# A change to a kernel

A Trainium2 kernel in raw Bass. Each change is traced through the code before it is run; then its result is given, and at the end why.

## The inputs

From the reference program:

~~~python
D_MODEL = 1024
BATCH = 1
SEQ = 512
DEPTH = 2
CHUNK = 64
D_FF = 2816
SSD_WIDTH = D_MODEL // 2
SSD_HEAD_DIM = 64
SSD_HEADS = SSD_WIDTH // SSD_HEAD_DIM
SSD_GROUPS = 2
SSD_STATE = 64
SSD_CONV = 4
SSD_CONV_DIM = SSD_WIDTH + 2 * SSD_GROUPS * SSD_STATE
HG_WIDTH = D_MODEL - SSD_WIDTH
HG_HEADS = 8
HG_VAL_HEAD = HG_WIDTH // HG_HEADS
HG_KEY_HEAD = 64
HG_KEY_DIM = HG_HEADS * HG_KEY_HEAD
HG_CHUNK = 16
D_MIX = SSD_WIDTH + HG_WIDTH
D_PROJ = SSD_WIDTH + SSD_CONV_DIM + SSD_HEADS + 2 * HG_KEY_DIM + 2 * HG_WIDTH
NORM_EPS = 1e-6
kernel_name = "hymba_ssd_hgrn2_macaron_trunk"
_drawn_inputs = setup_inputs
def setup_inputs(seed: int = 0) -> dict:
    key = jax.random.key(seed)
    ks = jax.random.split(key, 24)
    f32 = jnp.float32
    def nrm(k, shape, fan_in):
        return jax.random.normal(k, shape, f32) * (fan_in ** -0.5)
    def gain(k, shape):
        return 1.0 + 0.05 * jax.random.normal(k, shape, f32)
    u = jax.random.uniform(ks[11], (DEPTH, SSD_HEADS), f32)
    dt0 = jnp.exp(u * (jnp.log(0.1) - jnp.log(0.001)) + jnp.log(0.001))
    dt_bias = dt0 + jnp.log(-jnp.expm1(-dt0))
    return {
        "x": jax.random.normal(ks[0], (BATCH, SEQ, D_MODEL), f32),
        "ffn1_norm": gain(ks[1], (DEPTH, D_MODEL)),
        "ffn1_w_gate": nrm(ks[2], (DEPTH, D_MODEL, D_FF), D_MODEL),
        "ffn1_w_up": nrm(ks[3], (DEPTH, D_MODEL, D_FF), D_MODEL),
        "ffn1_w_down": nrm(ks[4], (DEPTH, D_FF, D_MODEL), D_FF),
        "mix_norm": gain(ks[5], (DEPTH, D_MODEL)),
        "w_in": nrm(ks[6], (DEPTH, D_MODEL, D_PROJ), D_MODEL),
        "ssd_conv_w": nrm(ks[7], (DEPTH, SSD_CONV, SSD_CONV_DIM), SSD_CONV),
        "ssd_conv_b": 0.02 * jax.random.normal(ks[8], (DEPTH, SSD_CONV_DIM), f32),
        "ssd_dt_bias": dt_bias,
        "ssd_a_log": jnp.log(jax.random.uniform(ks[9], (DEPTH, SSD_HEADS), f32, 1.0, 16.0)),
        "ssd_d": gain(ks[10], (DEPTH, SSD_HEADS)),
        "ssd_norm_w": gain(ks[12], (DEPTH, SSD_WIDTH)),
        "hg_lb_logits": 0.5 * jax.random.normal(ks[13], (DEPTH, HG_KEY_DIM), f32),
        "hg_norm_w": gain(ks[14], (DEPTH, HG_VAL_HEAD)),
        "w_out": nrm(ks[15], (DEPTH, D_MIX, D_MODEL), D_MIX),
        "ffn2_norm": gain(ks[16], (DEPTH, D_MODEL)),
        "ffn2_w_gate": nrm(ks[17], (DEPTH, D_MODEL, D_FF), D_MODEL),
        "ffn2_w_up": nrm(ks[18], (DEPTH, D_MODEL, D_FF), D_MODEL),
        "ffn2_w_down": nrm(ks[19], (DEPTH, D_FF, D_MODEL), D_FF),
        "final_norm": gain(ks[20], (D_MODEL,)),
    }
def setup_inputs(seed=0):
    import zlib
    import numpy as np
    out = dict(_drawn_inputs(seed))
    spreads = {}
    factors = {'ssd_conv_b': 2.851}
    for name, (base, spread) in spreads.items():
        noise = np.random.default_rng([zlib.crc32(name.encode()), seed]).standard_normal(out[name].shape)
        drawn = base * np.exp(spread * noise) if base else spread * noise
        out[name] = __import__('jax').numpy.asarray(drawn.astype(out[name].dtype))
    for name, factor in factors.items():
        out[name] = (out[name] * factor).astype(out[name].dtype)
    return out
~~~

## The kernel

This version passes the check below. Parts that the changes do not touch are left out, as marked.

~~~python
import numpy as np
import concourse.bass as bass
from concourse import mybir
from concourse.alu_op_type import AluOpType as ALU
from contextlib import ExitStack
F32 = mybir.dt.float32
F32R = mybir.dt.float32r
I32 = mybir.dt.int32
ACT = mybir.ActivationFunctionType
AX = mybir.AxisListType
P = 128
DEPTH = 2
T = 512
TC = T // P
# ... lines 15 to 22 left out
CH = 16
CT = P // CH
CREF = CH // 2 - 1
# ... lines 26 to 31 left out
PLAIN = 4
# ... lines 33 to 63 left out
AT = {kp: n for n, kp in enumerate(PROJ)}
TURNS = [None, AT["B", 0], AT["C", 0], AT["g", 0]]
SCORES = [AT["q", 1], AT["q", 2], AT["q", 3], AT["xs", 0]]
# ... lines 67 to 109 left out
    def __init__(self, sem, per=0, before=0, credit=0):
        self.sem, self.per, self.first = sem, per, before + credit + 1
# ... lines 112 to 115 left out
        self.eng, self.sem, self.base, self.n = eng, sem, 0, 0
# ... lines 117 to 121 left out
def trunk_kernel(nc, x_cols, cols, first_norm, logits, lead, up1, dn1, mix, dt_in, up2, dn2, out):
    ctx = ExitStack()
    with ctx:
# ... lines 125 to 218 left out
        e1 = [put(f"e1_{i}", [P, T], kib) for i, kib in enumerate((12, 50))]
        e2 = [put(f"e2_{i}", [P, T], kib) for i, kib in enumerate((14, 52))]
        e4 = [put(f"e4_{i}", [P, T], kib) for i, kib in enumerate((16, 54))]
        kdt = put("kdt", [P, TC, P], 20)
        w1 = [put(f"w1_{i}", [P, T], kib) for i, kib in enumerate((18, 56))]
        w2 = [place("w2_0", [P, T], 21.25), put("w2_1", [P, T], 58)]
# ... lines 225 to 227 left out
        e3 = [put(f"e3_{i}", [P, T], kib) for i, kib in enumerate((42, 60))]
        inv = (e1[1], e2[1], e4[1], w1[1])
# ... lines 230 to 306 left out
        g_out = ev("g_out", 2 * PLAIN, credit=2)
        u_out = ev("u_out", 2 * PLAIN, credit=2)
# ... lines 309 to 364 left out
        score = ev("score", 2 * NP)
# ... lines 366 to 463 left out
        def _(pool):
# ... lines 465 to 475 left out
            made(pool.memset(keep16[:, 0:T:CH], 0.0), 7)
# ... lines 477 to 499 left out
                def index(u):
                    return UNITS * c + u - PLAIN
# ... lines 502 to 569 left out
        def _(act):
# ... lines 571 to 602 left out
            with act.Fori(0, DEPTH) as l:
# ... lines 604 to 611 left out
                def ffn(c, wb, k0, gain0):
                    def index(u):
                        return UNITS * c + u - PLAIN
# ... lines 615 to 621 left out
                    def plain_silu(j):
                        act.wait_ge(g_out.sem, g_out.upto(l, PLAIN * c + j))
# ... lines 624 to 641 left out
                    def slot_hi(u, i):
# ... lines 643 to 646 left out
                        elif i == A22:
                            loaded_block(b + 1)
                            src = quarter(b + 1, 1)
                        elif i == S3:
# ... lines 651 to 712 left out
                    for part, (j0, j1) in enumerate(PARTS):
# ... lines 714 to 741 left out
                        for m in range(KD):
# ... lines 743 to 747 left out
                            elif part == 0:
# ... lines 749 to 759 left out
                def ready(e, k=0):
                    act.wait_ge(e.sem, e.upto(l, k))
# ... lines 762 to 780 left out
                def hg_exps(p):
                    ready(dist, 2 * p)
                    do(hexp, e2[p % 2][:], e1[p % 2][:], ACT.Exp, scale=-1.0)
                    do(hexp, e1[p % 2][:], e1[p % 2][:], ACT.Exp)
                    do(hexp, e3[p % 2][:], b[:, p, :], ACT.Exp)
                    ready(dist, 2 * p + 1)
                    do(hexp, e4[p % 2][:], e4[p % 2][:], ACT.Exp)
# ... lines 788 to 842 left out
                def chunk_decays():
                    def ends(j0, j1, step=1):
                        return b[:].rearrange("p a (c j i) -> p (a c) j i", j=CT, i=CH)[:, :, j0:j1:step, CH - 1]
# ... lines 846 to 856 left out
                for n, (kind, pr) in enumerate(PROJ):
# ... lines 858 to 912 left out
                    if n == AT["g", 0]:
# ... lines 914 to 918 left out
                        ready(score, 5)
# ... lines 920 to 965 left out
        def _(dve):
# ... lines 967 to 1017 left out
            for e, n in ((g_out, 2), (u_out, 2), (proj_out, 3), (x_tile, 2), (tanh_used, 2)):
# ... lines 1019 to 1027 left out
            def first_sum(m):
# ... lines 1029 to 1031 left out
                elif m:
# ... lines 1033 to 1049 left out
            with dve.Fori(0, DEPTH) as l:
# ... lines 1051 to 1056 left out
                def ready(e, k=0):
                    dve.wait_ge(e.sem, e.upto(l, k))
# ... lines 1059 to 1081 left out
                def ffn(c, wb, k0, gain0):
                    def index(u):
                        return UNITS * c + u - PLAIN
# ... lines 1085 to 1107 left out
                    def plain_gate(j):
                        ready(blk, wb + 2 * j)
                        made(g_out, tt(plain_g[c][:, j, :], bank(j % 2), r[:], ALU.mult))
                    def plain_up(j):
                        ready(blk, wb + 2 * j + 1)
                        made(u_out, tt(plain_u[c][:, j, :], bank(2 + j % 2), r[:], ALU.mult))
                    def plain_hidden(j):
                        ready(u_out, PLAIN * c + j)
# ... lines 1116 to 1129 left out
                    def make_sum(u, n):
# ... lines 1131 to 1139 left out
                        elif n == 1:
# ... lines 1141 to 1270 left out
                def evac(n):
# ... lines 1272 to 1276 left out
                    elif kind in ("B", "C", "xs"):
# ... lines 1278 to 1344 left out
                def by_chunks(ap):
                    return ap.rearrange("p (c i) -> p c i", i=CH)
                def hg_dist_first(p):
                    if p >= 2:
                        ready(score, 2 * p - 3)
                    ready(f_sum, p)
                    bb = by_chunks(b[:, p, :])
                    made(dist, tt(by_chunks(e1[p % 2][:]), bb,
                                  bb[:, :, CREF:CREF + 1].to_broadcast([P, T // CH, CH]), ALU.subtract))
                def hg_dist_end(p):
                    bb = by_chunks(b[:, p, :])
                    made(dist, tt(by_chunks(e4[p % 2][:]),
                                  bb[:, :, CH - 1:CH].to_broadcast([P, T // CH, CH]), bb, ALU.subtract))
                def hg_k(p):
                    ready(hexp, 4 * p)
                    made(key_mul, stt(e2[p % 2][:], km[:, p, :], col(OLB + p), e2[p % 2][:], ALU.mult, ALU.mult))
                    ready(hexp, 4 * p + 3)
                    made(key_mul, stt(e4[p % 2][:], km[:, p, :], col(OLB + p), e4[p % 2][:], ALU.mult, ALU.mult))
# ... lines 1363 to 1365 left out
                def hg_q(p):
                    ready(tanh_used, TANHS.index(("q", p)))
                    ready(hexp, 4 * p + 1)
                    made(query_mul, tt(e1[p % 2][:], g2[:, 1, :], e1[p % 2][:], ALU.mult))
                    ready(hexp, 4 * p + 2)
                    made(query_mul, tt(e3[p % 2][:], g2[:, 1, :], e3[p % 2][:], ALU.mult))
# ... lines 1372 to 1383 left out
                def by_chunk(ap, j=CT):
                    return ap.rearrange("p (c j i) -> p c j i", j=j, i=CH)
                def times(p, dst, src, table, cs, js, j=CT):
# ... lines 1387 to 1390 left out
                    made(level, tt(by_chunk(dst, j)[:, cs, js, :], by_chunk(src, j)[:, cs, js, :],
                                   f.unsqueeze(3).to_broadcast([*f.shape, CH]), ALU.mult))
                def key_levels(p):
# ... lines 1394 to 1396 left out
                    times(p, ks[:], e4[p % 2][:], to_k, slice(0, TC - 1), slice(0, CT))
                    times(p, w1[p % 2][:], e4[p % 2][:], f1[0], slice(0, TC), slice(0, CT // 2))
                    times(p, w2[p % 2][:], e4[p % 2][:], f2, slice(0, 2 * TC), slice(0, 2), 4)
                def query_levels(p):
# ... lines 1401 to 1403 left out
                    times(p, w1[p % 2][:], e3[p % 2][:], f1[1], slice(0, TC), slice(CT // 2, CT))
                    times(p, w2[p % 2][:], e3[p % 2][:], f2, slice(0, 2 * TC), slice(2, 4), 4)
                    times(p, qs[:, p % 2, :], e3[p % 2][:], to_q, slice(1, TC), slice(0, CT))
                def hg_mask(p):
                    if p >= 2:
                        ready(o_done, p - 2)
                    for h in range(2):
                        ready(score, 2 * p + h)
# ... lines 1412 to 1657 left out
        def _(pe):
# ... lines 1659 to 1683 left out
                last.then_inc(e.sem, 1)
            def norm_spreads(l, ph):
                pe.wait_ge(norm_rms.sem, norm_rms.upto(l, ph))
                spread(norm_spread, bank(NORM), rt)
            def h_tile(k, c=1):
                return hhi[c][:, k, :], hlo[c][:, k, :]
            for l in range(DEPTH):
                def ready(e, k=0):
                    pe.wait_ge(e.sem, e.upto(l, k))
                def norm_steps(ph, n, k):
                    if n == 0 and k in (0, KD - 1):
                        ready(x_low, KD * ph - KD + (KD - 2 if k == 0 else KD - 1))
                    if (n, k) == (0, 5):
                        norm_turns(l, ph)
                    if (n, k) == (1, 3):
                        norm_spreads(l, ph)
                def ffn(c, wb):
                    ph = 2 * c
                    def index(u):
                        return UNITS * c + u - PLAIN
                    def begin(b):
                        j, kind = b // 2, b % 2
                        free = (g_out, u_out)[kind]
                        ready(free, PLAIN * c + j - 2)
                        ready(split, wb + b)
                    def begin_lead(q):
                        jj, kind = q // 2, q % 2
                        free = (g_out, u_out)[kind]
                        ready(free, PLAIN * c + jj - 2)
                        pe.wait_ge(lead_split.sem, q + 1)
                        pe.wait_ge(split.sem, l * (W + q + 1) + 1)
                    def tile_products(q, k):
                        return products(bank(2 * (q % 2) + q // 2), q, k, h_tile(k, c), k == 0, k == KD - 1)
                    turns_at, spreads_at = (25, 30) if (l, c) == (0, 0) else (8, 15) if c else (6, 13)
                    def up_staggered():
                        taken = 0
                        for step in range(KD + NS - 1):
                            for q in range(NS):
                                k = step - q
                                if k == 0:
                                    if c == 0:
                                        begin_lead(q)
                                    else:
                                        begin(q)
                                        if q in (1, 2):
                                            ready(x_tile, KD + MIXED.index(3 - q))
                                if c == 0 and k == KD // 2:
                                    ready(split, wb + q)
                                if q == 0 and k < KD:
                                    ready(x_low, KD * ph - KD + k)
                                if 0 <= k < KD:
                                    last = tile_products(q, k)
                                    taken += 1
                                    if k == KD - 1:
                                        last.then_inc(blk.sem, 1)
                                    if taken == turns_at:
                                        norm_turns(l, ph)
                                    if taken == spreads_at:
                                        norm_spreads(l, ph)
                    def up(b):
                        begin(b)
                        for k in range(KD):
                            last = tile_products(b % NS, k)
                        last.then_inc(blk.sem, 1)
                    def half_product(u, i, dst, start):
                        cols = slice(MOVES[i] * HT, MOVES[i] * HT + HT)
                        wh, wl = slot(whi, i), slot(wlo, i)
                        for k in range(KH):
                            s = slice(k * P, k * P + P)
                            mm(bank(dst)[:, 0:HT], wh[:, s], thi[c][:, k, cols], start=start and k == 0, stop=False,
                               skip_group_check=True)
                            mm(bank(dst)[:, 0:HT], wh[:, s], tlo[c][:, k, cols], start=False, stop=False,
                               skip_group_check=True)
                            last = mm(bank(dst)[:, 0:HT], wl[:, s], thi[c][:, k, cols], start=False, stop=k == KH - 1,
                                      skip_group_check=True)
                        last.then_inc((unit_done if i < S3 else blk).sem, 1)
                    def unit(u, before):
                        q, z, y = unit_banks(u)
                        v, b = index(u), wb + up_block(u)
                        ready(slot_low_pool, 2 * v)
# ... lines 1764 to 1771 stand in the diff
                        half_product(u, A11, q, True)
# ... lines 1773 to 1779 stand in the diff
                        ready(unit_copied, 3 * v)
                        half_product(u, S2, q, False)
                        ready(slot_low_dve, 3 * v + 2)
# ... lines 1783 to 1789 stand in the diff
                        ready(unit_copied, 3 * v + 2)
                        half_product(u, S3, q, False)
                    def unit_end(u):
                        ready(split, wb + up_block(u) + 1)
                        ready(unit_out, 3 * index(u) + 2)
                        half_product(u, A22, unit_banks(u)[0], False)
                    def down(part, m, before):
                        j0, j1 = PARTS[part]
                        if part == 0 and m >= 2:
                            ready(x_part, KD * c + m - 2)
                        if part == 1:
                            if m < 2:
                                ready(x_part, KD * c + KD - 2 + m)
                            else:
                                ready(x_tile, KD * ph + m - 2)
                        for i, (k0, k1) in enumerate(PIECES[part]):
                            w = wb + down_block(part, m, i)
                            ready(split, w)
                            for j in range(k0, k1):
                                if m == 0 and j < PLAIN:
                                    ready(plain_low, PLAIN * c + j)
                                elif m == 0:
                                    ready(hid_low, index(j))
                                last = products(bank(DOWN + m % 2), w % NS, j - k0,
                                                (hid_hi_tile(c, j), hid_lo_tile(c, j)), j == j0, j == j1 - 1)
                                if j == j0 + 1 and before is not None:
                                    unit_end(before)
                            last.then_inc(blk.sem, 1)
                    up_staggered()
                    for b in range(NS, 2 * PLAIN):
                        up(b)
                    for part, (j0, j1) in enumerate(PARTS):
                        u0 = max(j0, PLAIN)
                        for u in range(u0, j1):
                            unit(u, u - 1 if u > u0 else None)
                        for m in range(KD):
                            down(part, m, j1 - 1 if m == 0 else None)
                ffn(0, 0)
                def cols_of(c):
                    return slice(c * P, (c + 1) * P)
                def values(i, w):
                    q = w % NS
                    for c in range(TC):
                        for kk in range(2):
                            k = 2 * i + kk
                            rows = slice(kk * T, kk * T + T)
                            mm(bank(4 + c), hhi[1][:, k, cols_of(c)], whi[:, q, rows], start=k == 0, stop=False)
                            mm(bank(4 + c), hlo[1][:, k, cols_of(c)], whi[:, q, rows], start=False, stop=False)
                            last = mm(bank(4 + c), hhi[1][:, k, cols_of(c)], wlo[:, q, rows],
                                      start=False, stop=k == KD - 1)
                    last.then_inc(blk.sem, 1)
                def dt_products():
                    ready(dt_w)
                    for k in range(KD):
                        g = 32 * (k % 4)
                        last = mm(bank(7)[g:g + 32, :], wg[:, k, :], x[:, k, :], start=k < 4, stop=k >= 4)
                    last.then_inc(dt_raw.sem, 1)
                def dt_select():
                    ready(dt_copied)
                    for c in range(TC):
                        last = pe.transpose(bank(3)[:, cols_of(c)], dtq[:, cols_of(c)], ident[:])
                    last.then_inc(dt_tokens.sem, 1)
                def dt_cumulate():
                    ready(dt_made)
                    mm(bank(3)[:, TC * 8:2 * TC * 8], causal[:], dts[:, 1].rearrange("p c h -> p (c h)"),
                       start=True, stop=True).then_inc(dt_sums.sem, 1)
                def chunk_ends():
                    ready(dt_tok)
                    mm(bank(3)[:, 2 * TC * 8:3 * TC * 8], ident[:, P - 1:P].to_broadcast([P, P]),
                       dts[:, 1].rearrange("p c h -> p (c h)"), start=True, stop=True).then_inc(last_sums.sem, 1)
                def sums_turn():
                    ready(to_end)
                    for c in range(TC):
                        last = pe.transpose(bank(3)[:, cols_of(c)], ahl[:, c, :].bitcast(F32), ident[:])
                    last.then_inc(acb_turned.sem, 1)
                def b_turn():
                    ready(tanh_used, TANHS.index(("cv", "B")))
                    for c in range(TC):
                        last = pe.transpose(bank(4)[:, cols_of(c)], bf[:, cols_of(c)], ident[:])
                    last.then_inc(b_turned.sem, 1)
                def cb_products():
                    ready(tanh_used, TANHS.index(("cv", "C")))
                    ready(score_masked, 5)
                    for c in range(TC):
                        for g in range(2):
                            gg = slice(HALF * g, HALF * g + HALF)
                            last = mm(bank(5 + g)[:, cols_of(c)], bf[gg, cols_of(c)], cf[gg, cols_of(c)],
                                      start=True, stop=True)
                            if c == TC - 1:
                                last.then_inc(cb.sem, 1)
                def hg_turn(p):
                    ready(level, 6 * p)
                    if p:
                        ready(state, p - 1)
                    else:
                        ready(acb_split)
                    for c in range(TC - 1):
                        last = pe.transpose(bank(3)[:, cols_of(c)], ks[:, cols_of(c)], ident[:])
                    last.then_inc(turned.sem, 1)
                def hg_scores_ready(p):
                    ready(level, 6 * p + 4)
                    if p == 0:
                        ready(v_tok, TC - 1)
                    elif p < 3:
# ... lines 1894 to 1923 stand in the diff
                    ready(kd_tok, p)
                    for c in range(TC - 1):
                        for h in range(2):
                            hh = slice(HALF * h, HALF * h + HALF)
                            last = mm(bank(3)[hh, HALF * c:HALF * c + HALF], kdt[:, c, hh], value(p, c, h),
                                      start=True, stop=True)
                    last.then_inc(contrib.sem, 1)
                def hg_outs(p):
                    hg_outs_inside(p)
                    hg_outs_before(p)
                def hg_outs_inside(p):
                    ready(score_masked, 2 * p + 1)
                    if p:
                        ready(o_out, 2 * p - 1)
                    for c in range(TC):
                        for h in range(2):
                            hh = slice(HALF * h, HALF * h + HALF)
                            mm(bank(7)[hh, cols_of(c)], value(p, c, h), sm[:, p % 2, h, cols_of(c)],
                               start=c == 0, stop=False, skip_group_check=True)
                def hg_outs_before_ready(p):
                    ready(state, p)
                    ready(level, 6 * p + 5)
                def hg_outs_before(p):
                    for c in range(1, TC):
                        for h in range(2):
                            hh = slice(HALF * h, HALF * h + HALF)
                            last = mm(bank(7)[hh, cols_of(c)], hs[hh, c - 1, :], qs[hh, p % 2, cols_of(c)],
                                      start=False, stop=c == TC - 1, skip_group_check=True)
                    last.then_inc(o_done.sem, 1)
                def ssd_turn(p):
                    ready(tanh_used, TANHS.index(("cv", p)))
                    ready(dt_tok)
                    if p == 0:
                        ready(state, NP - 1)
                        ready(score_masked, 2 * NP - 1)
                        ready(acb_split)
                        ready(to_end)
                    elif p in (2, 3):
                        ready(head_used, p - 2)
                    if p:
                        ready(xde_made, p - 1)
                        ready(seg, TC * 2 * p - 1)
                    for c in range(TC):
                        last = pe.transpose(bank(3)[:, cols_of(c)], xs[:, p % 2, cols_of(c)], ident[:])
                    last.then_inc(x_tok.sem, 1)
                    for h in range(2):
                        k = 2 * p + h
                        mm(bank(4 + h), pick2[:, k:k + 1].to_broadcast([P, P]), acbs[:],
                           start=True, stop=True).then_inc(sums.sem, 1)
                def ssd_contribs(p):
                    gg = slice(HALF * (p // 2), HALF * (p // 2) + HALF)
                    ready(xde_made, p)
                    if p:
                        ready(s_state, p - 1)
                    if p == 1:
                        ready(head_rows)
                    if p == 3:
                        ready(group_norm, 0)
                    for c in range(TC - 1):
                        for h in range(2):
                            hh = slice(HALF * h, HALF * h + HALF)
                            last = mm(bank(6)[hh, HALF * c:HALF * c + HALF], bt[:, c, gg], xde[:, c, hh],
                                      start=True, stop=True)
                    last.then_inc(s_contrib.sem, 1)
                def ssd_outs(p):
                    ready(s_state, p)
                    ready(lm_made, 2 * p + 1)
                    if p == 0:
                        ready(head_split)
                    elif p < 3:
                        ready(y_gated, p - 1)
                    else:
                        ready(ssd_y, 1)
                    for c in range(TC):
                        for h in range(2):
                            hh = slice(HALF * h, HALF * h + HALF)
                            mm(bank(7)[hh, cols_of(c)], xdt[:, c, hh], lm[:, h, cols_of(c)],
                               start=c == 0, stop=False, skip_group_check=True)
                    for c in range(1, TC):
                        for h in range(2):
                            hh = slice(HALF * h, HALF * h + HALF)
                            last = mm(bank(7)[hh, cols_of(c)], st[hh, c, :], cx[hh, cols_of(c)],
                                      start=False, stop=c == TC - 1, skip_group_check=True)
                    last.then_inc(y_done.sem, 1)
                def head_sums():
                    ready(o_out, 2 * NP - 1)
                    for p in range(NP):
                        last = mm(bank(7)[32 * p:32 * p + 8, :], headsum[:, 8 * p:8 * p + 8], km[:, p, :],
                                  start=True, stop=True)
                    last.then_inc(head_raw.sem, 1)
                def head_select():
                    ready(head_copied)
                    for c in range(TC):
                        last = pe.transpose(bank(7)[:, cols_of(c)], hsq[:, cols_of(c)], ident[:])
                    last.then_inc(head_sum.sem, 1)
                def head_turn():
                    ready(head_split)
                    ready(s_state, 0)
                    for c in range(TC):
                        last = pe.transpose(bank(6)[:, cols_of(c)], ahl[:, c, :].bitcast(F32), ident[:])
                    last.then_inc(head_turned.sem, 1)
                def head_spreads(p, bk):
                    ready(head_rows)
                    ready(hpick_made)
                    ready(xde_made, min(p + 1, 3))
                    ready(xdt_made, min(p + 1, 3))
                    ready(seg, TC * 2 * (min(p + 1, 3) + 1) - 1)
                    mm(bank(bk), hpick[:, 2 * p:2 * p + 2, :].rearrange("r h m -> r (h m)"), hrow[:],
                       start=True, stop=True).then_inc(head_spread.sem, 1)
                def group_sums(g):
                    ready(y_added, g)
                    ready(s_state, g + 2)
                    for c in range(TC):
                        if g == 0:
                            last = pe.transpose(bank(6)[:, cols_of(c)], sqb[:, cols_of(c)], ident[:])
                        else:
                            last = mm(bank(6)[:, c:c + 1], sqb[:, cols_of(c)], ones[:, 0:1], start=True, stop=True)
                    last.then_inc(group_sum.sem, 1)
                def group_spreads(g):
                    ready(group_norm, g)
                    ready(y_gated, 2 + g)
                    spread(group_spread, bank(7), rg)
                for i, (n, k0, k1) in enumerate(PBLOCKS):
                    w = MIX0 + i
                    ready(split, w)
                    if n < 0:
                        values(k0 // 2, w)
                        if k0 == 0:
                            chunk_ends()
                        if k0 == 4:
                            sums_turn()
                        if k1 == KD:
                            hg_turn(0)
                        continue
                    if k0 == 0:
                        ready(proj_out, n - 3)
                    for k in range(k0, k1):
                        norm_steps(1, n, k)
                        if k == KD - 1 and n in SCORES:
                            hg_scores_ready(SCORES.index(n))
                        if k == KD - 1 and n in OUTS:
                            hg_outs_before_ready(OUTS.index(n))
                        if k == KD - 1 and n == AT["g", 0]:
                            ready(b_tok)
                        if k == 3 and n == AT["xs", 1]:
                            head_select()
# ... lines 2070 to 2081 stand in the diff
                        hg_turn(TURNS.index(n))
                    if n == AT["C", 0]:
                        b_turn()
                    if n == AT["g", 0]:
                        cb_products()
                    if n == AT["f", 0]:
                        dt_products()
                    if n == AT["f", 1]:
                        dt_select()
                    if n == AT["f", 3]:
                        dt_cumulate()
                    if n == 18:
                        group_sums(0)
                    if n in (14, 16, 18, 20):
                        ssd_outs((n - 14) // 2)
                    if n in (12, 14, 16, 18):
                        ssd_turn((n - 12) // 2)
                    if n in (13, 15, 17, 19):
                        ssd_contribs((n - 13) // 2)
                    if n == AT["z", 0]:
                        head_sums()
                    if n == 15:
                        head_spreads(0, 3)
                    if n == 17:
                        head_spreads(1, 3)
                    if n == 19:
                        head_spreads(2, 3)
                        head_spreads(3, 4)
                        group_spreads(0)
                SOON, LATE = (0, 1, 4, 5, 6), (7, 2, 3)
                def out_products(m, ks):
                    w = OUT0 + m
                    for k in ks:
                        if m == 0:
                            if k < NP:
                                ready(ssd_low, k)
                            else:
                                ready(hg_low, k - NP)
                        moving = ((shi[:, k, :], slo[:, k, :]) if k < NP
                                  else (ohi[:, k - NP, :], olo[k - NP][:]))
                        last = products(bank(MIXED[m]), w % NS, k, moving, k == SOON[0], k == LATE[-1])
                    return last
                ready(head_used, 3)
                for m in range(4):
                    ready(split, OUT0 + m)
                    if m >= 2:
                        ready(proj_out, NPROJ - 2)
                    out_products(m, SOON)
                    if m == 0:
                        group_sums(1)
                    if m == 2:
                        group_spreads(1)
                for m in range(4):
                    out_products(m, LATE).then_inc(blk.sem, 1)
                for m in range(4, KD):
                    ready(split, OUT0 + m)
                    if m < 6:
                        ready(x_tile, KD + m - 4)
                    out_products(m, SOON)
                    out_products(m, LATE).then_inc(blk.sem, 1)
                ffn(1, FFN2)
            def turn(i, tiles):
                half, c = OUT_PIECES[i]
                for m in tiles:
                    j = m - half * (KD // 2)
                    last = mm(bank(OUT_BANKS[i])[:, j * P:(j + 1) * P], x[:, m, c * P:(c + 1) * P], gain_diag(m),
                              start=True, stop=True)
                return last
            FRONT, BACK = range(KD // 2), range(KD // 2, KD)
            pe.wait_ge(diag.sem, diag.upto(DEPTH - 1, 0))
            pe.wait_ge(x_tile.sem, x_tile.upto(DEPTH - 1, 3 * KD - 2))
            for c in range(2):
                turn(c, FRONT).then_inc(out_turned.sem, 1)
            turn(TC, BACK[:-1])
            norm_products(DEPTH, 0)
            turn(TC, BACK[-1:]).then_inc(out_turned.sem, 1)
            turn(TC + 1, BACK).then_inc(out_turned.sem, 1)
            turn(2, FRONT).then_inc(out_turned.sem, 1)
            turn(TC + 2, BACK).then_inc(out_turned.sem, 1)
            turn(3, FRONT).then_inc(out_turned.sem, 1)
# ... lines 2162 to 2214 left out
~~~

## The check

Each version is built for the chip and then run in the instruction-level simulator with its race detector on. The run must end, and the outputs must be finite and agree with the reference within bounds. A version can fail by a data race, a semaphore race, a deadlock, NaN or inf, wrong values, a read of memory that it has not written, or a refusal by the build. The simulator fills memory that was never written with NaN and refuses most reads of bytes that still belong to an earlier tile.

## Change 1, to the kernel above

~~~diff
--- before.py
+++ after.py
@@ -1764,8 +1764,9 @@
                         if u == PLAIN:
                             ready(terms_low_dve, KH * c + KH - 1)
                             ready(terms_low_pool, KH * c + KH - 1)
-                        if u < PLAIN + 2:
-                            ready(g_out, PLAIN * c + PLAIN - 1)
+                        if u == PLAIN:
+                            ready(g_out, PLAIN * c + PLAIN - 2)
+                        elif u == PLAIN + 1:
                             ready(u_out, PLAIN * c + PLAIN - 1)
                         else:
                             ready(hid, index(u - 2))
@@ -1773,7 +1774,9 @@
                         if before is not None:
                             unit_end(before)
                         ready(slot_low_dve, 3 * v)
-                        if u >= PLAIN + 2:
+                        if u == PLAIN:
+                            ready(g_out, PLAIN * c + PLAIN - 1)
+                        elif u >= PLAIN + 2:
                             ready(unit_out, 3 * (v - 2))
                         half_product(u, S1, z, True)
                         ready(slot_low_dve, 3 * v + 1)
@@ -1783,7 +1786,9 @@
                         ready(unit_copied, 3 * v + 1)
                         half_product(u, S4, z, False)
                         ready(slot_low_pool, 2 * v + 1)
-                        if u >= PLAIN + 2:
+                        if u == PLAIN:
+                            ready(u_out, PLAIN * c + PLAIN - 2)
+                        elif u >= PLAIN + 2:
                             ready(unit_out, 3 * (v - 2) + 1)
                         half_product(u, A12, y, True)
                         ready(split, b)
@@ -1894,30 +1899,26 @@
                         ready(score_masked, 2 * p - 1)
                     else:
                         ready(cb_copied, 1)
-                def hg_scores(p):
+                def hg_scores(p, c):
                     def scores(c, h, s0, t0, n, keys, queries):
                         c0 = c * P
                         hh = slice(HALF * h, HALF * h + HALF)
                         return mm(bank(5 + h)[s0:s0 + n, c0 + t0:c0 + t0 + n],
                                   keys[p % 2][hh, c0 + s0:c0 + s0 + n], queries[p % 2][hh, c0 + t0:c0 + t0 + n],
                                   start=True, stop=True)
-                    for c in range(TC):
-                        for s0 in range(0, P, 2 * CH):
-                            for h in range(2):
-                                scores(c, h, s0, s0, 2 * CH, e2, e1)
-                    for c in range(TC):
-                        for s0 in range(0, P, 2 * CH):
-                            for h in range(2):
-                                scores(c, h, s0, s0 + CH, CH, e4, e3)
-                    for c in range(TC):
-                        for s0 in range(0, P, 4 * CH):
-                            for h in range(2):
-                                scores(c, h, s0, s0 + 2 * CH, 2 * CH, w2, w2)
-                    for c in range(TC):
+                    for s0 in range(0, P, 2 * CH):
                         for h in range(2):
-                            last = scores(c, h, 0, 4 * CH, 4 * CH, w1, w1)
-                            if c == TC - 1:
-                                last.then_inc(score.sem, 1)
+                            scores(c, h, s0, s0, 2 * CH, e2, e1)
+                    for s0 in range(0, P, 2 * CH):
+                        for h in range(2):
+                            scores(c, h, s0, s0 + CH, CH, e4, e3)
+                    for s0 in range(0, P, 4 * CH):
+                        for h in range(2):
+                            scores(c, h, s0, s0 + 2 * CH, 2 * CH, w2, w2)
+                    for h in range(2):
+                        last = scores(c, h, 0, 4 * CH, 4 * CH, w1, w1)
+                        if c == TC - 1:
+                            last.then_inc(score.sem, 1)
                 def value(p, c, h):
                     return vt[:, c, P * p + HALF * h:P * p + HALF * h + HALF]
                 def hg_contribs(p):
@@ -2070,12 +2071,15 @@
                         if k == 5 and n == AT["z", 1]:
                             head_turn()
                         last = products(bank(n % 3), w % NS, k - k0, h_tile(k), k == 0, k == KD - 1)
+                        if n - 1 in SCORES and k < TC - 1:
+                            hg_scores(SCORES.index(n - 1), k + 1)
+                            if k == TC - 2:
+                                hg_contribs(SCORES.index(n - 1))
                     last.then_inc(blk.sem, 1)
                     if k1 < KD:
                         continue
                     if n in SCORES:
-                        hg_scores(SCORES.index(n))
-                        hg_contribs(SCORES.index(n))
+                        hg_scores(SCORES.index(n), 0)
                     if n in OUTS:
                         hg_outs(OUTS.index(n))
                     if n in TURNS:
~~~

### Trace

1. The hunks in order.
- Hunk 1 (`unit`, before A11): for u = 4 the wait on `g_out` 3 and `u_out` 3 becomes `g_out` 2. For u = 5 only `u_out` 3 stays.
- Hunk 2 (before S1, bank z): u = 4 gains `g_out` 3.
- Hunk 3 (before A12, bank y): u = 4 gains `u_out` 2.
- Hunk 4: `hg_scores(p, c)` issues one chunk. Banks 5 and 6, operands e1 to e4, w1, w2 and semaphore `score` are touched.
- Hunk 5: chunks 1 to 3 go after products k = 0, 1, 2 of projection n+1, and `hg_contribs` (bank 3, `contrib`) follows chunk 3. Chunk 0 stays after projection n.

2. Plain banks. `tile_products` uses `bank(2 * (q % 2) + q // 2)`: b = 4 (gate 2) is bank 0, b = 5 (up 2) is bank 2, b = 6 (gate 3) is bank 1, b = 7 (up 3) is bank 3. `plain_gate` reads `bank(j % 2)` and `plain_up` reads `bank(2 + j % 2)`, which agrees. So `g_out` 2 frees bank 0, `g_out` 3 bank 1, `u_out` 2 bank 2 and `u_out` 3 bank 3.

3. Does unit 4 use q, z, y = 0, 1, 2 and unit 5 start at 3? `unit_banks` is left out. The waits for u >= 6 free q by `hid`, z by `unit_out` 3(v-2) and y by 3(v-2)+1, so units alternate over two sets of three banks. The two `DOWN` banks then complete eight. The new waits fit set 0-1-2 for unit 4 and a second set that starts at 3 for unit 5, but this map is inferred, so some doubt remains.

4. Later writes within unit 4: S2 and S3 go to q and S4 to z, each after the first product into that bank, so they inherit the wait. A22 for unit 4 goes through `unit_end` to q. Unit 5 waits for `u_out` 3 before A11. `plain_gate(3)` was already met by unit 4's S1 wait, and PE handles its waits in program order. Nothing of the plain part is unguarded under the map of step 3.

5. Can the thinner waits expose an operand? `terms_low_dve`, `terms_low_pool`, `slot_low_*` and `split` waits stay, and they cover the terms and weight slots. The removed waits named only the evacuations of plain banks. The new ones are weaker or later on the same PE stream, so they add no cycle: before, the stronger set stood ahead of A11.

6. Scores order. Blocks overlap only within one c: e2/e1 writes rows s0..s0+31, columns s0..s0+31; e4/e3 then overwrites rows s0..s0+15, columns s0+16..s0+31. For s0 = 32, c = 1, the first block covers columns 160..191 and the second 176..191. The new order keeps e2/e1, e4/e3, w2, w1 in each c. All have `start=True, stop=True`, so they overwrite whatever `has_written` says; the Trainium skill (PSUM) says `first_mm` clears bits, not data.

7. Does clearing bits in banks 5, 6 or 3 hurt the open product group? That group sits in `bank(n % 3)`, banks 0 to 2. The zero region is one bank, so it is untouched. Head h always writes bank 5 + h, so row tiles of different heads do not share a bank, as before.

8. Increment counts. `hg_scores(p, 0)` gives none; c = 3 gives one per head at k = 2 (k + 1 = 3 = TC - 1). Total is 2 per p, 8 per layer, matching `ev("score", 2 * NP)`. The Trainium skill (TensorE) states that MATMULs complete in program order, so head 0's increment follows all writes to bank 5. `contrib` has one increment per p.

9. Python names. The inner functions have their own `last`, so the loop's `last.then_inc(blk.sem, 1)` still attaches to a product of projection n+1. Inner `scores(c, ...)` shadows c with the same value. The value blocks `continue` before the loop, and v_tok 3 is awaited before chunk 0 of p = 0, so they come earlier than the scores. k < 3 occurs once per projection whatever the piece boundary.

10. Operand readiness. `hg_scores_ready` stands at k = 7 of projection n and waits level 6p+4. `key_levels` gives 6p..6p+2 and `query_levels` 6p+3, 6p+4 for w1, w2, so all score operands exist; e1 to e4 were made earlier by DVE with completed increments.

11. Are e and w slots rewritten while chunks 1 to 3 are pending? `hg_dist_first(p)` waits `ready(score, 2 * p - 3)`, the second head of p - 2, before writing e1; the exps follow `dist`, and the levels follow those. For p = 2 that is score index 1, incremented after chunk 3 of p = 0. ACT's reuse near g0 carries `ready(score, 5)`. A delayed score delays these writers rather than racing them.

12. Bank 3 between the two halves. `hg_turn(p)` waits state p-1, and `hg_contribs(p)` waits `kd_tok` p. The next turn stands in `TURNS`, after the loop of its own projection. If B directly follows q 1, contribs(0) at k = 2 precedes `hg_turn(1)`. The order is preserved.

13. Could a post-projection step of n wait for work now moved to n+1? `hg_outs(p)` on the same n as scores(p) would deadlock. But `hg_outs_before_ready(p)` waits `state` p at k = 7, which in the old code preceded contribs(p) if n were equal, so OUTS[p] differs from SCORES[p] and comes later. Then k = 2 of n+1 precedes its k = 7 wait. `TURNS[1..3]` are B, C, g, never a SCORES index. `cb_products` sits at g0 and waits `score_masked` 5; scores(2) finish at k = 2 of the projection after q 3, at latest inside g0 if adjacent.

14. Last trip: scores(3) start at xs 0. `ssd_turn(0)` at n = 12 waits state 3 and mask 7, so xs 0 must not be 12. PROJ is left out. The waits at that turn include tanh ("cv", 0), computed from xs 0. With f, q, B, C, g 0 and xs 0 being twelve tiles, xs 0 at 11 is natural, and chunk 3 falls at k = 2 of 12, before the turn. This is likely, not proven.

15. Cross-engine cycle? Projection n+1 needs `split` of its block and `proj_out` n-2. A mask or state on DVE that waits for score p would have to precede evac(n-2) or that split. Slots number NS = 4 in `up_staggered`, so splits can run ahead, and evac(n-2) is three projections behind. ACT's `ready(score, 5)` has the same shape. The DVE and ACT order is in omitted lines and cannot be checked fully.

16. Weighing. No printed line shows a race, a miscount or a changed value. The riskiest access is unit 4's A11 into its q bank while gate 3 and both late up tiles are unread; `ready(g_out, PLAIN * c + PLAIN - 2)` closes it if q is bank 0. The other residual risk is a deadlock through the omitted DVE or ACT order. A pass is forecast.

Verdict before the run: it passes the check (chance of passing: 82 in 100).

### Result

The version passed the check. It also gave the right result on a Trainium2 chip.

## Why change 1 passed

A near version deadlocked:

~~~text
DeadlockException: Deadlock detected!
simulate(): machine quiescent with 10 timeline(s) still parked — deadlock:
  Core 0: PE waits for DVE, DVE waits for PE.
  The program has branches, so an instruction said to be still to come may never run.
  Core 0: PE is stuck at I-13448 (EventSemaphore, just before kernel.py:1667): state (Sem206) is 0 and must be >= 1. DVE I-8296 (TensorScalarPtr, kernel.py:1422) would add 1, but comes 7 instructions after I-8283, where DVE is stuck; 3 more instructions would add to it.
[cut]
~~~

From that version to this one:

~~~diff
--- before.py
+++ after.py
@@ -1918,6 +1918,6 @@
                     for h in range(2):
                         last = scores(c, h, 0, 4 * CH, 4 * CH, w1, w1)
-                    if c == TC - 1:
-                        last.then_inc(score.sem, 1)
+                        if c == TC - 1:
+                            last.then_inc(score.sem, 1)
                 def value(p, c, h):
                     return vt[:, c, P * p + HALF * h:P * p + HALF * h + HALF]
~~~

The easiest place to break is the split of `hg_scores(p, c)`: four calls for each p must still give two `score` increments. `hg_mask` waits `ready(score, 2 * p + h)` for h = 0 and 1, and the semaphore is declared `ev("score", 2 * NP)`, so each head needs its own increment. The passing version keeps `if c == TC - 1:` with `last.then_inc(score.sem, 1)` inside `for h in range(2)`: one for each head, on that head's last w1 product. PE finishes matmuls in program order, so it follows all chunks in bank 5 + h.

The near version has the two lines after the loop, giving one increment for each p, four a layer. The wait for score index 1 then needs a second increment, which PE would issue only in p = 1. The message shows `state` at 0 with PE waiting for 1, and DVE stuck seven instructions before its first `state` increment. That DVE stands at the h = 1 wait of `hg_mask(0)` is likely, since the message does not name its semaphore. The deciding rule is the counts in the code. The delayed chunks also precede the next `hg_turn` and the `state` wait at k = 7, since they are issued at k = 0 to 2.

The trace in hindsight. The forecast was right. Step 8 decided it: one increment for each head at c = 3, 2 for each p, 8 a layer. It did not quote the consumer `ready(score, 2 * p + h)`. Step 3 rested on the left-out `unit_banks`, step 14 on the left-out PROJ, and step 15 on left-out DVE and ACT order. The pass settles step 15's deadlock doubt, and with it step 14's, for the simulated run. It agrees with step 3 that unit 4 uses banks 0, 1, 2 and unit 5 starts at 3, without printing it. The correct result on the chip shows no harm there in that run.

To carry over. When a helper that signals once for each head is split into calls by chunk, count increments for each head over all calls against the consumer's indexed waits, and check the indentation of the increment relative to the head loop.
